# A change to a kernel

A Trainium2 kernel in Tile for eight cores. Each change is traced through the code before it is run; then its result is given, and at the end why.

## The inputs

From the reference program:

~~~python
D_MODEL = 1024
BATCH = 1
SEQ = 1024
DEPTH = 2
GRID_W = 64
CTX_LEN = 256
N_MIXERS = 2
MIXER_MLA = 0
MIXER_CONV = 1
N_HEADS = 8
QK_NOPE = 128
QK_ROPE = 64
V_HEAD = 128
Q_LORA = 256
KV_LORA = 128
CONV_W = 3
D_FF = ((8 * D_MODEL + 3 * 256 - 1) // (3 * 256)) * 256
ROPE_THETA = 10000.0
NORM_EPS = 1e-6
Q_BLOCK = 128
ATTN_SCALE = 1.0 / math.sqrt(QK_NOPE + QK_ROPE)
N_MLA_LAYERS = (DEPTH + N_MIXERS - 1) // N_MIXERS
N_CONV_LAYERS = DEPTH // N_MIXERS
kernel_name = "hybrid_mla_shortconv_dit_block"
_drawn_inputs = setup_float32
def setup_float32(seed: int = 0) -> dict:
    key = jax.random.key(0)
    ks = jax.random.split(key, 24)
    f32 = jnp.float32
    def nrm(k, shape, scale):
        return jax.random.normal(k, shape, f32) * scale
    def gain(k, shape):
        return 1.0 + 0.02 * jax.random.normal(k, shape, f32)
    d = D_MODEL
    return {
        "x": nrm(ks[0], (BATCH, SEQ, d), 1.0),
        "c": nrm(ks[1], (BATCH, d), 1.0),
        "ctx": nrm(ks[2], (BATCH, CTX_LEN, d), 1.0),
        "c_ctx": nrm(ks[3], (d,), 1.0),
        "ada_w": nrm(ks[4], (DEPTH, d, 6 * d), 0.5 * d ** -0.5),
        "ada_b": nrm(ks[5], (DEPTH, 6 * d), 0.02),
        "norm_mix": gain(ks[6], (DEPTH, d)),
        "norm_ffn": gain(ks[7], (DEPTH, d)),
        "mla_w_dq": nrm(ks[8], (N_MLA_LAYERS, d, Q_LORA), d ** -0.5),
        "mla_q_norm": gain(ks[9], (N_MLA_LAYERS, Q_LORA)),
        "mla_w_uq": nrm(ks[10], (N_MLA_LAYERS, Q_LORA, N_HEADS * (QK_NOPE + QK_ROPE)), Q_LORA ** -0.5),
        "mla_w_dkv": nrm(ks[11], (N_MLA_LAYERS, d, KV_LORA + QK_ROPE), d ** -0.5),
        "mla_kv_norm": gain(ks[12], (N_MLA_LAYERS, KV_LORA)),
        "mla_w_ukv": nrm(ks[13], (N_MLA_LAYERS, KV_LORA, N_HEADS * (QK_NOPE + V_HEAD)), KV_LORA ** -0.5),
        "mla_w_o": nrm(ks[14], (N_MLA_LAYERS, N_HEADS * V_HEAD, d), (N_HEADS * V_HEAD) ** -0.5),
        "conv_w_in": nrm(ks[15], (N_CONV_LAYERS, d, 3 * d), d ** -0.5),
        "conv_w": nrm(ks[16], (N_CONV_LAYERS, CONV_W, d), CONV_W ** -0.5),
        "conv_w_out": nrm(ks[17], (N_CONV_LAYERS, d, d), d ** -0.5),
        "ffn_w_gate": nrm(ks[18], (DEPTH, d, D_FF), d ** -0.5),
        "ffn_w_up": nrm(ks[19], (DEPTH, d, D_FF), d ** -0.5),
        "ffn_w_down": nrm(ks[20], (DEPTH, D_FF, d), D_FF ** -0.5),
        "final_norm": gain(ks[21], (d,)),
    }
def setup_float32(seed=0):
    import zlib
    import numpy as np
    out = dict(_drawn_inputs(seed))
    spreads = {}
    factors = {'ctx': 6.91,
     'norm_mix': 4.946,
     'norm_ffn': 6.331,
     'mla_q_norm': 8.0,
     'mla_kv_norm': 8.0,
     'final_norm': 2.752}
    for name, (base, spread) in spreads.items():
        noise = np.random.default_rng([zlib.crc32(name.encode()), seed]).standard_normal(out[name].shape)
        drawn = base * np.exp(spread * noise) if base else spread * noise
        out[name] = __import__('jax').numpy.asarray(drawn.astype(out[name].dtype))
    for name, factor in factors.items():
        out[name] = (out[name] * factor).astype(out[name].dtype)
    return out
def setup_inputs():
    return {k: jnp.asarray(v).astype(jnp.bfloat16) for k, v in setup_float32(0).items()}
~~~

## The kernel

This version passes the check below. Parts that the changes do not touch are left out, as marked.

~~~python
import math
import numpy as np
from concourse import bass, mybir
from concourse.masks import make_identity
from concourse.replica_groups import (
    PhysicalAddress,
    get_dma_mask_from_physical,
    logical_to_physical_core_id,
)
A8 = ("core_a", "core_b", "hbm")
DT = mybir.dt
F32, BF, HF = DT.float32, DT.bfloat16, DT.float16
ALU = mybir.AluOpType
AF = mybir.ActivationFunctionType
AX = mybir.AxisListType
PSUM = bass.MemoryType.PSUM
D, T, C, H, FF = 1024, 128, 32, 8, 2816
TC = T + C
NKEY = 8 * TC
SCALE = 1.0 / math.sqrt(192.0)
EPS = 1e-6
GROUPS = [list(range(8))]
def input_shard_spec():
    return {
        "x": (None, A8, None),
        "ctx": (None, A8, None),
        "c": (None, A8),
        "c_ctx": (A8,),
        "ada_w": (None, A8, None),
        "ffn_w_gate": (None, None, "hbm"),
        "ffn_w_up": (None, None, "hbm"),
        "ffn_w_down": (None, "hbm", None),
    }
def rope_tables():
    n = np.arange(1024)
    freqs = (10000.0 ** (-np.arange(16, dtype=np.float64) / 16)).astype(np.float32)
    row = (n // 64).astype(np.float32)[:, None] * freqs
    col = (n % 64).astype(np.float32)[:, None] * freqs
    cos = np.concatenate([np.cos(row), np.cos(row), np.cos(col), np.cos(col)], 1).T
    sin = np.concatenate([-np.sin(row), np.sin(row), -np.sin(col), np.sin(col)], 1).T
# ... lines 41 to 49 left out
def kernel(tc, ins, outs):
# ... lines 51 to 54 left out
    SYNC = mybir.DependencyInfo(mybir.DependencyClass.Sync, mybir.DependencyReason.DATA)
    def after(dma, other):
        tc.add_manual_dep(dma.ins, other.ins.name, SYNC, reason="order of DMA queue")
    with ExitStack() as es:
        es.enter_context(tc.manual_schedule(engines=None))
        const = es.enter_context(tc.sbuf_pool(name="const", bufs=1))
        acts = es.enter_context(tc.sbuf_pool(name="acts", bufs=1))
        wk = es.enter_context(tc.sbuf_pool(name="wk", bufs=2))
        wk1 = es.enter_context(tc.sbuf_pool(name="wk1", bufs=1))
        ws = es.enter_context(tc.sbuf_pool(name="ws", bufs=9))
        es2 = es.enter_context(ExitStack())
        early = es2.enter_context(tc.sbuf_pool(name="early", bufs=1))
        cc2 = const.tile([128, 2], BF, name="cc2")
        aw0 = early.tile([128, 2048], BF, name="aw0")
        xrow = early.tile([128, 1024], BF, name="xrow")
        crow = early.tile([32, 1024], BF, name="crow")
        prmA = early.tile([96, 128], BF, name="prmA")
        prmB = early.tile([67, 128], BF, name="prmB")
        wdkv = early.tile([128, 8, 192], BF, name="wdkv")
        tab = early.tile([128, 448], HF, name="tab")
        wdq = early.tile([128, 8, 256], BF, name="wdq")
        wuq = early.tile([128, 2, 1536], BF, name="wuq")
        wukv = early.tile([128, 2048], BF, name="wukv")
# ... lines 78 to 88 left out
        ev0 = early.tile([128, 9, 32], F32, name="ev0")
        ev1 = acts.tile([128, 8, 32], F32, name="ev1")
        kvall = acts.tile([128, 2, 8, TC], HF, name="kvall")
# ... lines 92 to 95 left out
        idn = const.tile([128, 128], BF, name="idn")
        make_identity(nc, idn[:])
        ones = const.tile([128, 128], BF, name="ones")
        nc.vector.memset(ones[:], 1.0)
        avg = {n: const.tile([128, 128], BF, name=f"avg{n}") for n in (128, 256, D)}
        zeros = const.tile([128, 512], BF, name="zeros")
        nc.vector.memset(zeros[:], 0.0)
        eps = const.tile([128, 1], F32, name="eps")
        nc.vector.memset(eps[:], EPS)
        idh = const.tile([128, 128], HF, name="idh")
        nc.vector.tensor_copy(out=idh[:], in_=idn[:])
        for n in avg:
            nc.vector.memset(avg[n][:], 1.0 / n)
        ssx = early.tile([128, 4], F32, name="ssx")
        nc.vector.memset(ssx[:], 1.0)
# ... lines 111 to 118 left out
        colA = const.tile([128, 96], F32, name="colA")
        colB = const.tile([128, 67], F32, name="colB")
        mod0 = const.tile([128, 16, 2], F32, name="mod0")
        mod1 = const.tile([128, 80], F32, name="mod1")
# ... lines 123 to 125 left out
        cvd = const.tile([128, 24, 128], BF, name="cvd")
        loads = []
        def chunk(src, nk, ncol):
            t = ws.tile([128, 4096], BF, name="wst", tag="wst")
            v = t[:, 0 : nk * ncol].rearrange("p (k n) -> p k n", k=nk)
            d = nc.sync.dma_start(out=v, in_=src)
            if len(loads) >= 3:
                after(d, loads[-3])
            loads.append(d)
            return v
        def rstd_of(ms, width):
            lnv = wk.tile([128, 160], F32, name="lnv", tag="lnv")
            nc.scalar.activation(lnv[:, 0:width], ms, AF.Ln, bias=eps[:])
            r = wk.tile([128, 160], F32, name="rstd", tag="rstd")
            nc.scalar.activation(r[:, 0:width], lnv[:, 0:width], AF.Exp, scale=-0.5)
            return r[:, 0:width]
        GRP = ((0, 4), (4, 6), (6, 8))
        GRP4 = ((0, 4), (4, 6), (6, 7), (7, 8))
        sq = wk1.tile([128, 8, T], BF, name="sq")
        xab = wk1.tile([128, 8, 130], BF, name="xab")
        def update(x_out, x_in, y, a, b, gate, A, B):
            if a == 0 and A is not None:
                nc.vector.tensor_copy(out=xab[:, :, 128], in_=B)
            for n in range(a, b):
                nc.vector.scalar_tensor_tensor(
                    out=x_out[:, n, :], in0=y(n), scalar=gate[:, n : n + 1], in1=x_in[:, n, :], op0=ALU.mult, op1=ALU.add
                )
            if a == 0 and A is not None:
                for n in range(0, b, 2):
                    nc.gpsimd.tensor_scalar(
                        out=xab[:, n, 0:128], in0=x_out[:, n, :], scalar1=A[:, n : n + 1], scalar2=None, op0=ALU.mult
                    )
            for n in range(a, b, 2):
                if a == 0 and A is not None:
                    nc.scalar.activation(
                        xab[:, n + 1, 0:128], x_out[:, n + 1, :], AF.Identity, scale=A[:, n + 1 : n + 2]
                    )
                m = min(n + 2, b)
                nc.scalar.activation(sq[:, n:m, :], x_out[:, n:m, :], AF.Square)
            if a > 0 and A is not None:
                for n in range(a, b):
                    nc.vector.tensor_scalar(
                        out=xab[:, n, 0:128], in0=x_out[:, n, :], scalar1=A[:, n : n + 1], scalar2=None, op0=ALU.mult
                    )
        FAST = (1, 0, 3, 2, 4, 5, 6, 7)
        def normed(dst, x, A, B, ws_, ps_):
            ss = bank(5)
            def sums(ks):
                for k in ks:
                    nc.tensor.matmul(ss[:, 0:T], lhsT=avg[D][:], rhs=sq[:, k, :], start=k == 0, stop=k == 7)
            for i, k in enumerate(FAST):
                for w_, p_ in zip(ws_, ps_):
# ... lines 178 to 184 left out
                if i == 3:
                    sums(range(4, 8))
            r = rstd_of(ss[:, 0:T], T)
            xr = wk1.tile([128, 8, T], F32, name="xr", tag="xr")
            for k in range(8):
                nc.vector.scalar_tensor_tensor(
                    out=xr[:, k, :], in0=x[:, k, :], scalar=A[:, k : k + 1], in1=r, op0=ALU.mult, op1=ALU.mult
                )
                nc.scalar.activation(dst[:, k, :], xr[:, k, :], AF.Identity, bias=B[:, k : k + 1])
            return r
        def unscaled(p_, r, tag):
            v = p_[:, 0:387].rearrange("p (j t) -> p j t", t=129)
            t = wk1.tile([128, 3, T], F32, name=tag, tag=tag)
            b_ = wk1.tile([128, 3], F32, name=tag + "b", tag=tag + "b")
            nc.vector.tensor_tensor(
                out=t[:], in0=v[:, :, 0:128], in1=r.unsqueeze(1).to_broadcast([128, 3, T]), op=ALU.mult
            )
            nc.vector.tensor_copy(out=b_[:], in_=v[:, :, 128])
            return t, b_
        fresh = []
        def opened(i):
            p_ = bank(i)
            fresh.append(p_)
            return p_
        def first(p_):
            for n, f in enumerate(fresh):
                if f is p_:
                    del fresh[n]
                    return True
            return False
        def first_tiles(outs_, src):
            for k in range(8):
                for p_, c_, w_, j in outs_:
                    nc.tensor.matmul(
                        tilecol(p_, c_), lhsT=w_[:, k, j * 128 : j * 128 + 128], rhs=src[:, k, :],
                        start=first(p_), stop=k == 7, skip_group_check=True,
                    )
        def tilecol(p_, j):
            return p_[:, j * 128 : j * 128 + 128]
        xc = acts.tile([128, 8, T], BF, name="xc")
        xA = acts.tile([128, 8, T], F32, name="xA")
        qabs = acts.tile([128, 8, T], HF, name="qabs")
        qr2 = acts.tile([128, 8, T], HF, name="qr2")
        ckvk = acts.tile([128, 10, 128], HF, name="ckvk")
        oT = acts.tile([128, 8, 128], HF, name="oT")
        qsc = const.tile([128, 2], F32, name="qsc")
        ps = es.enter_context(tc.tile_pool(name="ps", bufs=1, space=PSUM))
        def bank(i, dt=F32):
            return ps.tile(
                [128, 2048 // mybir.dt.size(dt)], dt, name=f"b{i}", tag=f"b{i}_{mybir.dt.size(dt)}", offset=i * 2048
            )
        def busy(n, i, w=512):
            p_ = bank(i)
            for _ in range(n):
                nc.tensor.matmul(p_[:, 0:w], lhsT=ones[:], rhs=zeros[:, 0:w], start=True, stop=True)
        if True:
            ce = early.tile([128, 2], F32, name="ce")
            nc.scalar.activation(ce[:], cc2[:], AF.Exp, scale=-1.0)
            nc.vector.tensor_scalar(out=ce[:], in0=ce[:], scalar1=1.0, scalar2=None, op0=ALU.add)
            cr = early.tile([128, 2], F32, name="cr")
            nc.vector.reciprocal(out=cr[:], in_=ce[:])
            cs = early.tile([128, 2], F32, name="cs")
            nc.vector.tensor_tensor(out=cs[:], in0=cc2[:], in1=cr[:], op=ALU.mult)
            c4 = const.tile([128, 2, 2], BF, name="c4")
            nc.vector.tensor_copy(out=c4[:, :, 0], in_=cs[:])
# ... lines 250 to 258 left out
            snd0 = early.tile([128, 32], F32, name="snd0")
# ... lines 260 to 278 left out
            sqj = early.tile([128, 512], BF, name="sqj")
            sqv = early.tile([128, 512], BF, name="sqv")
            lnx = early.tile([128, 2], F32, name="lnx")
            rx = early.tile([128, 2], F32, name="rx")
            xs = early.tile([128, 1024], HF, name="xs")
            cs_ = early.tile([32, 1024], HF, name="cs_")
            def squares_a(row, n_, c_):
                nc.scalar.activation(sqj[0:n_, :], row[:, 0:512], AF.Square, accum_out=ssx[0:n_, c_ : c_ + 1])
            def squares_v(row, n_, c_):
                nc.vector.scalar_tensor_tensor(
                    out=sqv[0:n_, :], in0=row[:, 512:1024], scalar=1.0, in1=row[:, 512:1024], op0=ALU.mult, op1=ALU.mult,
                    accum_out=ssx[0:n_, c_ + 2 : c_ + 3],
                )
            def total(n_, c_):
                nc.vector.tensor_tensor(
                    out=ssx[0:n_, c_ : c_ + 1], in0=ssx[0:n_, c_ : c_ + 1], in1=ssx[0:n_, c_ + 2 : c_ + 3], op=ALU.add
                )
            def rows_rstd(n_, c_):
                o_ = lnx[0:n_, c_ : c_ + 1]
                nc.scalar.activation(o_, ssx[0:n_, c_ : c_ + 1], AF.Ln, bias=eps[0:n_, :], scale=1.0 / D)
                nc.scalar.activation(rx[0:n_, c_ : c_ + 1], o_, AF.Exp, scale=-0.5)
            squares_a(xrow, 128, 1)
            squares_v(xrow, 128, 1)
# ... lines 302 to 312 left out
            nc.gpsimd.tensor_scalar(
                out=ev0[:, 8, 16:32], in0=ev0[:, 8, 16:32], scalar1=1.0, scalar2=None, op0=ALU.add
            )
            px = bank(7, BF)
# ... lines 317 to 319 left out
            for o_ in (384, 0):
                n_ = 640 if o_ else 384
                nc.vector.tensor_scalar(
                    out=xs[:, o_ : o_ + n_], in0=xrow[:, o_ : o_ + n_], scalar1=rx[:, 1:2], scalar2=None, op0=ALU.mult
                )
            XR = [bank(0, HF), bank(1, HF)]
            for k in (3, 4, 5, 6, 7, 0, 1, 2):
                nc.tensor.transpose(XR[k > 2][:, k * 128 : k * 128 + 128], xs[:, k * 128 : k * 128 + 128], idh[:])
            nc.scalar.activation(cs_[:], crow[:], AF.Identity, scale=rx[0:32, 0:1])
            XRc = bank(2, HF)
            for k in range(8):
                nc.tensor.transpose(XRc[:, k * 32 : k * 32 + 32], cs_[:, k * 128 : k * 128 + 128], idh[0:32, 0:32])
# ... lines 332 to 338 left out
            A0 = early.tile([128, 8, 2], F32, name="A0")
            nc.vector.tensor_tensor(
                out=A0[:], in0=mod0[:, 8:16, :], in1=nmix[0].unsqueeze(2).to_broadcast([128, 8, 2]), op=ALU.mult
            )
            h0 = early.tile([128, 8, TC], HF, name="h0")
            xcr = early.tile([128, 8, 32], F32, name="xcr")
            def h0_tile(k):
                src = XR[k > 2][:, k * 128 : k * 128 + 128]
                if k < 3:
                    nc.vector.tensor_scalar(
                        out=h0[:, k, 0:T], in0=src, scalar1=A0[:, k, 0:1], scalar2=mod0[:, k, 0:1],
                        op0=ALU.mult, op1=ALU.add,
                    )
                else:
                    nc.scalar.activation(h0[:, k, 0:T], src, AF.Identity, bias=mod0[:, k, 0:1], scale=A0[:, k, 0:1])
            for k in (3, 4, 0, 5, 1, 6, 2, 7):
                h0_tile(k)
            nc.vector.tensor_tensor(
                out=xcr[:], in0=XRc, in1=A0[:, :, 1:2].to_broadcast([128, 8, 32]), op=ALU.mult
            )
            nc.vector.tensor_tensor(
                out=h0[:, :, T:TC], in0=xcr[:], in1=mod0[:, 0:8, 1:2].to_broadcast([128, 8, 32]), op=ALU.add
            )
            wkr = early.tile([128, 8, 2, 128], BF, name="wkr")
# ... lines 363 to 371 left out
                    nc.vector.tensor_copy(out=dst[:, :, :, b, :], in_=src[:, :, :, 1 - b, :])
            nc.vector.tensor_copy(out=colB[:, 16:67], in_=pt[:, 16:67])
            pk = [bank(3 + i, F32)[:, 0:160] for i in range(3)]
            KO = (3, 4, 0, 5, 1, 6, 2, 7)
            pq_ = opened(2)
            pq = pq_[:, 0:256].rearrange("p (j t) -> p j t", j=2)
            def q_latent(ks):
                for k in ks:
                    for j in range(2):
                        nc.tensor.matmul(
                            pq[:, j, :], lhsT=wdq[:, k, j * 128 : j * 128 + 128], rhs=h0[:, k, 0:T],
                            start=first(pq_), stop=k == KO[7], skip_group_check=True,
                        )
            for i, k in enumerate(KO):
                nc.tensor.matmul(pk[0], lhsT=wdkv[:, k, 0:128], rhs=h0[:, k, :], start=i == 0, stop=i == 7)
            sqk = wk.tile([128, 160], BF, name="sqk", tag="sqk")
            nc.scalar.activation(sqk[:], pk[0], AF.Square)
            ssk = bank(6, F32)
            for k in range(8):
                nc.tensor.matmul(pk[1], lhsT=wkr[:, k, 0, :], rhs=h0[:, k, :], start=k == 0, stop=k == 7)
                if k == 6:
                    nc.tensor.matmul(ssk[:, 0:TC], lhsT=avg[128][:], rhs=sqk[:], start=True, stop=True)
            for k in range(8):
                nc.tensor.matmul(pk[2], lhsT=wkr[:, k, 1, :], rhs=h0[:, k, :], start=k == 0, stop=k == 7)
            q_latent(KO)
            wukT = early.tile([128, 8, 128], BF, name="wukT")
            pw = bank(1, BF)
            for h in range(8):
                nc.tensor.transpose(pw[:, h * 128 : h * 128 + 128], wukv[:, h * 256 : h * 256 + 128], idn[:])
            rk = rstd_of(ssk[:, 0:TC], TC)
            nc.scalar.copy(out=wukT[:, 0:4, :].rearrange("p h n -> p (h n)"), in_=pw[:, 0:512])
            kvs = early.tile([128, 2, TC], HF, name="kvs")
            t1 = wk.tile([128, 160], F32, name="t1", tag="t1")
            nc.vector.tensor_tensor(out=t1[:], in0=pk[1], in1=tab[:, 0:160], op=ALU.mult)
            t2 = wk.tile([128, 160], F32, name="t2", tag="t2")
            nc.vector.tensor_tensor(out=t2[:], in0=pk[2], in1=tab[:, 160:320], op=ALU.mult)
            nc.vector.scalar_tensor_tensor(
                out=kvs[:, 0, :], in0=pk[0], scalar=kvw, in1=rk, op0=ALU.mult, op1=ALU.mult
            )
            gate1 = nc.vector.tensor_tensor(out=kvs[:, 1, :], in0=t1[:], in1=t2[:], op=ALU.add)
            qa = early.tile([128, 2, 128], HF, name="qa")
            for j in range(2):
                nc.vector.tensor_scalar(
                    out=qa[:, j, :], in0=pq[:, j, :], scalar1=qnw[:, j : j + 1], scalar2=None, op0=ALU.mult
                )
            inc = cc.remote_dma_broadcast_einops(
                kvall[:], kvs[:], remote_sem=cc.sems[1], repeat="R p a f -> S p a R f"
            )
            cc.wait_inc(cc.sems[1], inc, acquire=[kvall[:]])
            aw1 = []
            for a_, b_, n_ in ((0, 2048, 4096), (1, 0, 4096), (1, 4096, 2048)):
                aw1.append(chunk(ins["ada_w"][a_, :, b_ : b_ + n_].unsqueeze(1), 1, n_))
            after(loads[0], gate1)
            wor = ins["mla_w_o"][0].rearrange("(k p) n -> p k n", p=128)
            wo = [chunk(wor[:, j * 4 : j * 4 + 4, :], 4, 1024) for j in range(2)]
            wqr = early.tile([128, 2, 8, 128], BF, name="wqr")
            wuq_h = wuq[:].rearrange("p k (h n) -> p k h n", h=8)
            for g in range(2):
                hs = slice(g * 4, g * 4 + 4)
                eng = nc.gpsimd if g else nc.vector
                for k in range(2):
                    eng.tensor_copy(out=wqr[:, k, hs, 0:64], in_=wuq_h[:, k, hs, 128:192])
                    src = wuq_h[:, k, hs, 128:192].rearrange("p h (g b e) -> p h g b e", g=2, b=2)
                    dst = wqr[:, k, hs, 64:128].rearrange("p h (g b e) -> p h g b e", g=2, b=2)
                    for b in range(2):
                        eng.tensor_copy(out=dst[:, :, :, b, :], in_=src[:, :, :, 1 - b, :])
            for i in range(24):
                nc.gpsimd.tensor_scalar(
                    out=cvd[:, i, :], in0=idn[:], scalar1=cvw[:, i : i + 1], scalar2=None, op0=ALU.mult
                )
            fdg = const.tile([128, 8, 128], BF, name="fdg")
            for i in range(8):
                nc.gpsimd.tensor_scalar(
                    out=fdg[:, i, :], in0=idn[:], scalar1=fnw[:, i : i + 1], scalar2=None, op0=ALU.mult
                )
            qn = [wk.tile([128, 512], HF, name="qn", tag="qn") for _ in range(2)]
            def q_nope(g, p_):
                for i in range(4):
                    h = g * 4 + i
                    for j in range(2):
                        nc.tensor.matmul(
                            p_[:, i * 128 : i * 128 + 128], lhsT=wuq[:, j, h * 192 : h * 192 + 128], rhs=qa[:, j, :],
                            start=j == 0, stop=j == 1,
                        )
                nc.scalar.copy(out=qn[g][:], in_=p_[:])
            def q_rope(g, p_):
                for i in range(4):
                    for j in range(2):
                        nc.tensor.matmul(
                            p_[:, i * 128 : i * 128 + 128], lhsT=wqr[:, j, g * 4 + i, :], rhs=qa[:, j, :],
                            start=j == 0, stop=j == 1,
                        )
                nc.vector.tensor_tensor(
                    out=qr2[:, g * 4 : g * 4 + 4, :],
                    in0=p_[:].rearrange("p (i t) -> p i t", i=4),
                    in1=tab[:, 320:448].unsqueeze(1).to_broadcast([128, 4, 128]),
                    op=ALU.mult,
                )
            def q_absorb(g, p_):
                for i in range(4):
                    nc.tensor.matmul(
                        p_[:, i * 128 : i * 128 + 128], lhsT=wukT[:, g * 4 + i, :], rhs=qn[g][:, i * 128 : i * 128 + 128],
                        start=True, stop=True,
                    )
                nc.scalar.copy(out=qabs[:, g * 4 : g * 4 + 4, :].rearrange("p i t -> p (i t)"), in_=p_[:])
            q_nope(0, bank(4))
            q_rope(0, bank(5))
            q_absorb(0, bank(6))
            nc.scalar.copy(out=wukT[:, 4:8, :].rearrange("p h n -> p (h n)"), in_=pw[:, 512:1024])
            sqq = wk.tile([128, 2, 128], BF, name="sqq", tag="sqq")
            nc.scalar.activation(sqq[:], pq, AF.Square)
            q_nope(1, bank(4))
            q_rope(1, bank(3))
            def q_scale():
                ssq = bank(3, F32)
                for j in range(2):
                    nc.tensor.matmul(ssq[:, 0:1], lhsT=sqq[:, j, :], rhs=avg[256][:, 0:1], start=j == 0, stop=j == 1)
                rq = rstd_of(ssq[:, 0:1], 1)
                nc.vector.tensor_scalar(out=qsc[:, 0:1], in0=rq, scalar1=SCALE, scalar2=None, op0=ALU.mult)
                nc.vector.tensor_scalar(out=qsc[:, 1:2], in0=rq, scalar1=-SCALE, scalar2=None, op0=ALU.mult)
        if True:
            kvT = kvall[:, 0].rearrange("p r t -> p (r t)")
            krT = kvall[:, 1].rearrange("p r t -> p (r t)")
            olq = acts.tile([128, 8, 128], HF, name="olq")
            olT = acts.tile([128, 8, 128], HF, name="olT")
            S, nm, prob, rl, pT, l_, Yb = {}, {}, {}, {}, {}, {}, {}
            def score(h):
                S[h] = ps.tile([128, 1536], F32, name="S", tag=f"S{h % 2}", offset=(h % 2) * 6144)
                for a, n in ((0, 512), (512, 512), (1024, 256)):
                    nc.tensor.matmul(S[h][:, a : a + n], lhsT=qabs[:, h, :], rhs=kvT[:, a : a + n], start=True, stop=False)
                    nc.tensor.matmul(S[h][:, a : a + n], lhsT=qr2[:, h, :], rhs=krT[:, a : a + n], start=False, stop=True)
            def maxi(h):
                mx = wk.tile([128, 1], F32, name="mx", tag="mx")
                nc.vector.tensor_reduce(out=mx[:], in_=S[h][:, 0:NKEY], axis=AX.X, op=ALU.max)
                if h == 0:
                    q_scale()
                nm[h] = wk.tile([128, 1], F32, name="nm", tag="nm")
                nc.vector.tensor_scalar(out=nm[h][:], in0=mx[:], scalar1=qsc[:, 1:2], scalar2=None, op0=ALU.mult)
            def expo(h):
                prob[h] = wk.tile([128, NKEY], HF, name="prob", tag="prob")
                l_[h] = wk.tile([128, 1], F32, name="l", tag="l", bufs=4)
                nc.scalar.activation(
                    prob[h][:], S[h][:, 0:NKEY], AF.Exp, bias=nm[h][:], scale=qsc[:, 0:1], accum_out=l_[h][:]
                )
            def trans(h):
                X = bank(6, HF)
                for i in range(8):
                    nc.tensor.transpose(X[:, i * 128 : i * 128 + 128], prob[h][:, i * 128 : i * 128 + 128], idh[:])
                Yb[h] = bank(7, HF)
                for i in range(2):
                    c0 = 1024 + i * 128
                    nc.tensor.transpose(Yb[h][:, i * 128 : i * 128 + 128], prob[h][:, c0 : c0 + 128], idh[:])
                pT[h] = wk.tile([128, 10, 128], HF, name="pT", tag="pT")
                pf = pT[h][:].rearrange("p a b -> p (a b)")
                nc.vector.tensor_copy(out=pf[:, 0:1024], in_=X[:])
                nc.scalar.copy(out=pf[:, 1024:1280], in_=Yb[h][:, 0:256])
                rl[h] = wk.tile([128, 1], F32, name="rl", tag="rl", bufs=3)
                nc.vector.reciprocal(out=rl[h][:], in_=l_[h][:])
            def pv(h):
                o_ = Yb[h][:, 512:768].bitcast(F32)
                for i in range(10):
                    nc.tensor.matmul(o_, lhsT=pT[h][:, i, :], rhs=ckvk[:, i, :], start=i == 0, stop=i == 9)
                nc.scalar.activation(olq[:, h, :], o_, AF.Identity, scale=rl[h][:])
            def values_a(a, b, pz):
                for h in range(a, b):
                    nc.tensor.transpose(pz[:, (h - a) * 128 : (h - a) * 128 + 128], olq[:, h, :], idh[:])
                nc.vector.tensor_copy(
                    out=olT[:, a:b, :].rearrange("p i t -> p (i t)"), in_=pz[:, 0 : (b - a) * 128]
                )
            def values_b(a, b, po):
                for h in range(a, b):
                    nc.tensor.matmul(
                        po[:, (h - a) * 128 : (h - a) * 128 + 128], lhsT=wukv[:, h * 256 + 128 : h * 256 + 256],
                        rhs=olT[:, h, :], start=True, stop=True,
                    )
                nc.scalar.copy(out=oT[:, a:b, :].rearrange("p i t -> p (i t)"), in_=po[:, 0 : (b - a) * 128])
            score(0)
            nc.scalar.copy(out=xc[:].rearrange("p k t -> p (k t)"), in_=px[:])
            q_absorb(1, bank(5))
            maxi(0)
            ckvk_ps = [(bank(6, HF), 0, 8), (bank(7, HF), 8, 2)]
            for pz, a, n in ckvk_ps:
                for i in range(n):
                    nc.tensor.transpose(pz[:, i * 128 : i * 128 + 128], kvT[:, (a + i) * 128 : (a + i) * 128 + 128], idh[:])
            def ckvk_copy(pz, a, n):
                nc.scalar.copy(out=ckvk[:, a : a + n, :].rearrange("p a b -> p (a b)"), in_=pz[:, 0 : n * 128])
            ckvk_copy(*ckvk_ps[0])
            score(1)
            expo(0)
            ckvk_copy(*ckvk_ps[1])
            snd1 = acts.tile([128, 80], F32, name="snd1")
            def ada2(dst, a, b, o_=0):
                for n in range(a, b):
                    nc.tensor.matmul(
                        dst[:, (n - o_) * 2 : (n - o_) * 2 + 2],
                        lhsT=aw1[n // 32][:, 0, (n % 32) * 128 : (n % 32) * 128 + 128],
                        rhs=c4f[:, 0:2], start=True, stop=True,
                    )
            GI = (0, 0, 0, 0, 1, 1, 2, 2)
            def wo_y(n):
                c0 = (n - GRP[GI[n]][0]) * 128
                return B_[GI[n]][:, c0 : c0 + 128]
            def wo_part(k0, k1, ns):
                for n in ns:
                    for k in range(k0, k1):
                        nc.tensor.matmul(
                            wo_y(n), lhsT=wo[k // 4][:, k % 4, n * 128 : n * 128 + 128],
                            rhs=oT[:, k, :], start=first(B_[GI[n]]), stop=k == 7, skip_group_check=True,
                        )
            A_ = bank(6)
            ada2(A_, 0, 32)
            maxi(1)
            nc.vector.tensor_reduce(
                out=snd1[:, 0:32], in_=A_[:, 0:64].rearrange("p (n b) -> p n b", b=2), axis=AX.X, op=ALU.add
            )
            inc = cc.remote_dma_broadcast_einops(
                ev1[:], snd1[:, 0:32], remote_sem=cc.sems[2], repeat="R p f -> S p R f"
            )
            cc.wait_inc(cc.sems[2], inc, acquire=[ev1[:]])
            for j in range(8):
                if j + 2 < 8:
                    score(j + 2)
                    if j != 5:
                        maxi(j + 2)
                if j < 6:
                    expo(j + 1)
                if j == 6:
                    p2 = bank(1)
                    ada2(p2, 32, 48, 32)
                if j == 7:
                    ada2(p2, 48, 68, 32)
                if j > 0:
                    pv(j - 1)
                if j == 6:
                    values_a(0, 4, bank(0, HF))
                if j == 7:
                    values_b(0, 4, bank(0))
                trans(j)
                if j == 5:
                    maxi(7)
                if j == 6:
                    expo(7)
            B_ = [opened(2)]
            wo_part(0, 4, range(0, 3))
            wo_part(0, 4, range(3, 4))
            B_ += [opened(3), opened(4)]
            values_a(4, 7, bank(0, HF))
            wo_part(0, 4, range(4, 5))
            pv(7)
            values_b(4, 7, bank(0))
            wo_part(0, 4, range(5, 7))
            values_a(7, 8, bank(0, HF))
            wo_part(0, 4, range(7, 8))
            wo_part(4, 7, range(0, 1))
            values_b(7, 8, bank(0))
            wo_part(4, 7, range(1, 5))
            nc.vector.tensor_reduce(out=mod1[:, 0:32], in_=ev1[:].rearrange("p r f -> p f r"), axis=AX.X, op=ALU.add)
            nc.vector.tensor_tensor(out=mod1[:, 0:32], in0=mod1[:, 0:32], in1=colA[:, 16:48], op=ALU.add)
            g1 = [mod1[:, 0:8], mod1[:, 48:56]]
            sh2 = [mod1[:, 8:16], mod1[:, 56:64]]
            g2 = [mod1[:, 24:32], mod1[:, 72:80]]
            sh1_1 = mod1[:, 32:40]
            Affn = const.tile([128, 2, 8], F32, name="Affn")
            Amix = const.tile([128, 8], F32, name="Amix")
            def acol(dst, s, w_):
                nc.vector.scalar_tensor_tensor(out=dst, in0=s, scalar=1.0, in1=w_, op0=ALU.add, op1=ALU.mult)
            acol(Affn[:, 0, :], mod1[:, 16:24], nffn[0])
            for a, b in GRP:
                wo_part(4, 7, range(max(a, 5), b))
                wo_part(7, 8, range(a, b))
                update(xA, xc, wo_y, a, b, g1[0], Affn[:, 0, :], sh2[0])
        es3.close()
        es2.close()
        late = es.enter_context(tc.sbuf_pool(name="late", bufs=1, reuse_waits="tile"))
        def proj(wch, src, a, b, tag):
            y = opened(tag)
            for ks in ((range(4), range(4, 8)) if b - a > 1 else (range(8),)):
                for n in range(a, b):
                    for k in ks:
                        nc.tensor.matmul(
                            tilecol(y, n - a), lhsT=wch[k // 4][:, k % 4, n * 128 : n * 128 + 128], rhs=src[:, k, :],
                            start=first(y), stop=k == 7, skip_group_check=True,
                        )
            return y
        es4 = es.enter_context(ExitStack())
        hP = [late.tile([128, 8, T], BF, name=f"hP{i}") for i in range(2)]
        prt = [late.tile([128, 8, T], BF, name=f"prt{i}") for i in range(2)]
        ebuf = late.tile([128, 10, 16], BF, name="ebuf")
        ev2 = late.tile([128, 8, 48], F32, name="ev2")
        cc = es4.enter_context(
            tc.collective(
                replica_groups=GROUPS,
                shared_outs=[hP[0][:], hP[1][:], prt[0][:], prt[1][:], ebuf[:, 1:9, :], ev2[:]],
                sems=8,
            )
# ... lines 667 to 681 left out
        GN, GS = (3, 4, 4), (0, 3, 7)
        fin = late.tile([128, 8, 1024], BF, name="fin")
        tick = late.tile([1, 8], F32, name="tick")
        def ffn(i, xT, x_out, last, A_next, B_next):
# ... lines 686 to 688 left out
            hT = wk1.tile([128, 8, T], BF, name="hT", tag="hT")
            w, cd = [], []
            def load_w(g):
                cs = slice(GS[g] * 128, (GS[g] + GN[g]) * 128)
                w.append((chunk(wgr[:, :, cs], 8, GN[g] * 128), chunk(wur[:, :, cs], 8, GN[g] * 128)))
            def load_rest(gate=None):
                n_ = len(loads)
                load_w(2)
                if gate is not None:
                    after(loads[n_], gate)
                for g in range(3):
                    cd.append(chunk(wdr[:, g * 4 : min(g * 4 + 4, 11), :], min(4, 11 - g * 4), 1024))
# ... lines 701 to 723 left out
            aT = late.tile([128, 2, 11, T], BF, name="aT", tag="aT")
            tg, bg = unscaled(p0[0], r, "tg")
            tu, bu = unscaled(p0[1], r, "tu")
            sg = wk.tile([128, 512], BF, name="sg", tag="sg")
            for j in range(3):
                nc.scalar.activation(tilecol(sg, j), tg[:, j, :], AF.Silu, bias=bg[:, j : j + 1])
                nc.vector.scalar_tensor_tensor(
                    out=aT[:, 0, j, :], in0=tu[:, j, :], scalar=bu[:, j : j + 1], in1=tilecol(sg, j), op0=ALU.add, op1=ALU.mult
                )
            flip = True
            for g, half in ((1, 0), (0, 1), (1, 1), (2, 1), (2, 0)):
                n = GN[g]
                src = hP[i] if half else hT
                if g == 1 and half == 0:
                    pg, pu = p1
                else:
                    flip = not flip
                    pg, pu = (bank(0), bank(1)) if flip else (bank(6), bank(7))
                    for w_, p_ in zip(w[g], (pg, pu)):
                        for j in range(n):
# ... lines 744 to 751 left out
                sg = wk.tile([128, 512], BF, name="sg", tag="sg")
                nc.scalar.activation(sg[:, 0 : n * 128], pg[:, 0 : n * 128], AF.Silu)
                nc.vector.tensor_tensor(
                    out=aT[:, half, GS[g] : GS[g] + n, :].rearrange("p a b -> p (a b)"),
                    in0=pu[:, 0 : n * 128],
                    in1=sg[:, 0 : n * 128],
                    op=ALU.mult,
                )
            nc.scalar.preload_act_table_set("natural_log_exp_and_others")
# ... lines 761 to 767 left out
            def down(half, n0, n1, tag):
                y = bank(tag)
                for d in range(n0, n1):
                    for k in range(11):
                        nc.tensor.matmul(
                            y[:, (d - n0) * 128 : (d - n0) * 128 + 128],
                            lhsT=cd[k // 4][:, k % 4, d * 128 : d * 128 + 128],
                            rhs=aT[:, half, k, :],
                            start=k == 0,
                            stop=k == 10,
                        )
                return y
            yb = late.tile([128, 8, T], BF, name="yb", tag="yb")
            for p in range(2):
                y = down(1, p * 4, p * 4 + 4, 3 + p)
                yp = yb[:, p * 4 : p * 4 + 4, :].rearrange("p a b -> p (a b)")
                if p:
                    nc.vector.tensor_copy(out=yp, in_=y[:])
                else:
                    nc.scalar.copy(out=yp, in_=y[:])
                to_partner(prt[i][:, p * 4 : p * 4 + 4, :], yb[:, p * 4 : p * 4 + 4, :], sem_p[i * 2 + p])
            for d in range(8):
                nc.vector.scalar_tensor_tensor(
                    out=xT[:, d, :], in0=prt[i][:, d, :], scalar=g2[i][:, d : d + 1], in1=xT[:, d, :],
                    op0=ALU.mult, op1=ALU.add,
                )
            for (a, b), t in zip(GRP4, (2, 3, 4, last)):
# ... lines 795 to 797 left out
        hT = wk1.tile([128, 8, T], BF, name="hT", tag="hT")
        wir = ins["conv_w_in"][0].rearrange("(k p) n -> p k n", p=128)
        pid_v = nc.vector.partition_id()
        z = late.tile([128, 8, 130], BF, name="z")
        nc.vector.memset(ebuf[:, 0, :], 0.0)
        nc.vector.memset(ebuf[:, 9, :], 0.0)
        bt = late.tile([128, 8, 128], BF, name="bt")
        def mm_in(c_, tag):
            p_ = bank(tag)[:].rearrange("p (j t) -> p j t", j=4)
            for j in range(4):
                for k in range(8):
                    nc.tensor.matmul(
                        p_[:, j, :], lhsT=c_[:, k, j * 128 : j * 128 + 128], rhs=hT[:, k, :], start=k == 0, stop=k == 7
                    )
            return p_
# ... lines 813 to 829 left out
        ct = wk1.tile([128, 4, 128], F32, name="ct", tag="ct")
        for j in range(3):
            nc.scalar.activation(ct[:, j, :], tg[:, j, :], AF.Identity, bias=bg[:, j : j + 1])
            nc.vector.scalar_tensor_tensor(
                out=z[:, j, 1:129], in0=tu[:, j, :], scalar=bu[:, j : j + 1], in1=ct[:, j, :], op0=ALU.add, op1=ALU.mult
            )
        nc.scalar.copy(out=ct[:, 3, :], in_=tilecol(q[0], 0))
        nc.vector.tensor_tensor(out=z[:, 3, 1:129], in0=tilecol(q[0], 1), in1=ct[:, 3, :], op=ALU.mult)
        ct = wk1.tile([128, 4, 128], F32, name="ct", tag="ct")
        p_c, p_x = (p_[:].rearrange("p (j t) -> p j t", j=4) for p_ in q[1:])
        nc.scalar.copy(out=ct[:], in_=p_c)
        nc.vector.tensor_tensor(out=z[:, 4:8, 1:129], in0=p_x, in1=ct[:], op=ALU.mult)
        esnd = late.tile([128, 2, 8], BF, name="esnd")
        nc.vector.tensor_copy(out=esnd[:, 0, :], in_=z[:, :, 1])
# ... lines 844 to 848 left out
        for g in range(2):
            p_b = mm_in(cb[g], g)
            nc.scalar.copy(out=bt[:, g * 4 : g * 4 + 4, :], in_=p_b)
        gate2 = nc.vector.tensor_copy(
            out=z[:, :, 0:1], in_=ebuf[:, bass.ds(pid_v, 1), 8:16].rearrange("p o k -> p k o")
# ... lines 854 to 857 left out
        uT = late.tile([128, 8, 128], BF, name="uT")
        for g in range(2):
# ... lines 860 to 869 left out
            nc.vector.tensor_tensor(
                out=uT[:, g * 4 : g * 4 + 4, :], in0=p_u, in1=bt[:, g * 4 : g * 4 + 4, :], op=ALU.mult
            )
        for (a, b), t in zip(GRP4, (2, 3, 4, 0)):
# ... lines 874 to 876 left out
        xfin = late.tile([128, 8, T], BF, name="xfin")
        ffn(1, xA, xfin, 7, None, None)
        after(loads[n_loads + 2], gate2)
        es4.close()
        ysb = late.tile([128, 1024], BF, name="ysb")
        pieces = ((0, 2), (2, 4), (4, 6), (6, 8))
        cc = es.enter_context(tc.collective(replica_groups=GROUPS, shared_outs=[fin[:]], sems=len(pieces)))
        OB = [bank(i) for i in (0, 1, 6, 2)]
        ss = bank(5)
        def rows(k):
            nc.tensor.matmul(tilecol(OB[k // 2], k % 2), lhsT=xfin[:, k, :], rhs=fdg[:, k, :], start=True, stop=True)
        def sums(ks):
            for k in ks:
                nc.tensor.matmul(ss[:, 0:1], lhsT=sq[:, k, :], rhs=avg[D][:, 0:1], start=k == 0, stop=k == 7)
        for k in range(6):
            rows(k)
# ... lines 893 to 895 left out
        sums(range(6, 8))
        r = rstd_of(ss[:, 0:1], 1)
        for p_, (a, b) in enumerate(pieces):
            src = OB[p_][:, 0:256]
            dst = ysb[:, a * 128 : b * 128]
            if p_ % 2:
                nc.scalar.activation(dst, src, AF.Identity, scale=r)
            else:
                nc.vector.tensor_scalar(out=dst, in0=src, scalar1=r, scalar2=None, op0=ALU.mult)
        outr = out[0].rearrange("(r p) f -> p r f", p=128)
        nc.sync.dma_start(out=outr[:, 0, :], in_=ysb[:])
        for sends in ((0, 1, 2, 3),):
            for arm in tc.SwitchCoreId([mybir.EngineType.Pool], n=512):
                rank = arm.logical % 8
                def phys_of(r_):
                    return logical_to_physical_core_id(arm.logical - rank + r_, arm.node_id_4, trn_type="TRN2")
                def mask(r_):
                    return get_dma_mask_from_physical(phys_of(r_), phys_of(0))
# ... lines 914 to 916 left out
                for p_ in sends:
                    cols = slice(pieces[p_][0] * 128, pieces[p_][1] * 128)
                    if rank:
# ... lines 920 to 922 left out
                        )
                    else:
                        cc.wait_inc(
                            cc.sems[p_], sum(bin(mask(r_)).count("1") for r_ in range(1, 8)), acquire=[fin[:, :, cols]]
# ... lines 927 to 930 left out
~~~

## The check

Each version is built for the chip and then run in the instruction-level simulator with its race detector on. The run must end, and the outputs must be finite and agree with the reference within bounds. A version can fail by a data race, a semaphore race, a deadlock, NaN or inf, wrong values, a read of memory that it has not written, or a refusal by the build. The simulator fills memory that was never written with NaN and refuses most reads of bytes that still belong to an earlier tile. Tile gives a tile its slot at its first write; tiles of one tag take their slots in the order in which the code first writes them, while other ready work may be reordered; a deadlock over slots is found when the kernel is built.

## Change 1, to the kernel above

~~~diff
--- before.py
+++ after.py
@@ -474,21 +474,20 @@
                         start=True, stop=True,
                     )
                 nc.scalar.copy(out=qabs[:, g * 4 : g * 4 + 4, :].rearrange("p i t -> p (i t)"), in_=p_[:])
-            q_nope(0, bank(4))
-            q_rope(0, bank(5))
-            q_absorb(0, bank(6))
-            nc.scalar.copy(out=wukT[:, 4:8, :].rearrange("p h n -> p (h n)"), in_=pw[:, 512:1024])
             sqq = wk.tile([128, 2, 128], BF, name="sqq", tag="sqq")
             nc.scalar.activation(sqq[:], pq, AF.Square)
+            q_nope(0, bank(4))
+            nc.scalar.copy(out=wukT[:, 4:8, :].rearrange("p h n -> p (h n)"), in_=pw[:, 512:1024])
+            q_rope(0, bank(5))
+            ssq = bank(7, F32)
+            for j in range(2):
+                nc.tensor.matmul(ssq[:, 0:1], lhsT=sqq[:, j, :], rhs=avg[256][:, 0:1], start=j == 0, stop=j == 1)
+            q_absorb(0, bank(6))
             q_nope(1, bank(4))
             q_rope(1, bank(3))
-            def q_scale():
-                ssq = bank(3, F32)
-                for j in range(2):
-                    nc.tensor.matmul(ssq[:, 0:1], lhsT=sqq[:, j, :], rhs=avg[256][:, 0:1], start=j == 0, stop=j == 1)
-                rq = rstd_of(ssq[:, 0:1], 1)
-                nc.vector.tensor_scalar(out=qsc[:, 0:1], in0=rq, scalar1=SCALE, scalar2=None, op0=ALU.mult)
-                nc.vector.tensor_scalar(out=qsc[:, 1:2], in0=rq, scalar1=-SCALE, scalar2=None, op0=ALU.mult)
+            rq = rstd_of(ssq[:, 0:1], 1)
+            nc.vector.tensor_scalar(out=qsc[:, 0:1], in0=rq, scalar1=SCALE, scalar2=None, op0=ALU.mult)
+            nc.vector.tensor_scalar(out=qsc[:, 1:2], in0=rq, scalar1=-SCALE, scalar2=None, op0=ALU.mult)
         if True:
             kvT = kvall[:, 0].rearrange("p r t -> p (r t)")
             krT = kvall[:, 1].rearrange("p r t -> p (r t)")
@@ -503,8 +502,6 @@
             def maxi(h):
                 mx = wk.tile([128, 1], F32, name="mx", tag="mx")
                 nc.vector.tensor_reduce(out=mx[:], in_=S[h][:, 0:NKEY], axis=AX.X, op=ALU.max)
-                if h == 0:
-                    q_scale()
                 nm[h] = wk.tile([128, 1], F32, name="nm", tag="nm")
                 nc.vector.tensor_scalar(out=nm[h][:], in0=mx[:], scalar1=qsc[:, 1:2], scalar2=None, op0=ALU.mult)
             def expo(h):
@@ -523,8 +520,12 @@
                     nc.tensor.transpose(Yb[h][:, i * 128 : i * 128 + 128], prob[h][:, c0 : c0 + 128], idh[:])
                 pT[h] = wk.tile([128, 10, 128], HF, name="pT", tag="pT")
                 pf = pT[h][:].rearrange("p a b -> p (a b)")
-                nc.vector.tensor_copy(out=pf[:, 0:1024], in_=X[:])
-                nc.scalar.copy(out=pf[:, 1024:1280], in_=Yb[h][:, 0:256])
+                if h == 0:
+                    nc.scalar.copy(out=pf[:, 0:1024], in_=X[:])
+                    nc.vector.tensor_copy(out=pf[:, 1024:1280], in_=Yb[h][:, 0:256])
+                else:
+                    nc.vector.tensor_copy(out=pf[:, 0:1024], in_=X[:])
+                    nc.scalar.copy(out=pf[:, 1024:1280], in_=Yb[h][:, 0:256])
                 rl[h] = wk.tile([128, 1], F32, name="rl", tag="rl", bufs=3)
                 nc.vector.reciprocal(out=rl[h][:], in_=l_[h][:])
             def pv(h):
@@ -547,18 +548,21 @@
                 nc.scalar.copy(out=oT[:, a:b, :].rearrange("p i t -> p (i t)"), in_=po[:, 0 : (b - a) * 128])
             score(0)
             nc.scalar.copy(out=xc[:].rearrange("p k t -> p (k t)"), in_=px[:])
-            q_absorb(1, bank(5))
+            q_absorb(1, bank(7))
             maxi(0)
-            ckvk_ps = [(bank(6, HF), 0, 8), (bank(7, HF), 8, 2)]
-            for pz, a, n in ckvk_ps:
+            def ckvk_trans(pz, a, n):
                 for i in range(n):
                     nc.tensor.transpose(pz[:, i * 128 : i * 128 + 128], kvT[:, (a + i) * 128 : (a + i) * 128 + 128], idh[:])
             def ckvk_copy(pz, a, n):
                 nc.scalar.copy(out=ckvk[:, a : a + n, :].rearrange("p a b -> p (a b)"), in_=pz[:, 0 : n * 128])
-            ckvk_copy(*ckvk_ps[0])
+            ckvk_ps = (bank(6, HF), 0, 8)
+            ckvk_trans(*ckvk_ps)
+            ckvk_copy(*ckvk_ps)
             score(1)
+            ckvk_ps = (bank(7, HF), 8, 2)
+            ckvk_trans(*ckvk_ps)
             expo(0)
-            ckvk_copy(*ckvk_ps[1])
+            ckvk_copy(*ckvk_ps)
             snd1 = acts.tile([128, 80], F32, name="snd1")
             def ada2(dst, a, b, o_=0):
                 for n in range(a, b):
~~~

### Trace

**1. The diff, in order.**
- Hunk 1a: `sqq` (tag `sqq`, reads `pq` in bank 2) moves before `q_nope(0, bank(4))`. The second `wukT` copy (reads `pw`, bank 1) moves between `q_nope(0)` and `q_rope(0)`.
- Hunk 1b: `q_scale` goes. Its two matmuls now write `ssq = bank(7, F32)` instead of `bank(3, F32)`, between `q_rope(0)` and `q_absorb(0)`. `rstd_of(ssq[:, 0:1], 1)` and the two writes of `qsc` follow `q_rope(1, bank(3))`.
- Hunk 2: `maxi(0)` no longer calls `q_scale`.
- Hunk 3: in `trans(0)` only, the copies out of `X` and `Yb` exchange engines.
- Hunk 4: `q_absorb(1, ...)` uses bank 7 instead of 5. The two ckvk blocks are split: bank 6 before `score(1)`, bank 7 after it.

No remote semaphore, shape or SBUF pool changes.

**2. The move of `sqq`.** `pq` covers columns 0 to 255 of `pq_ = opened(2)` and is complete after `q_latent(KO)`. `qa` reads `pq` on VectorE before this point, and `sqq` reads it on ScalarE; both are ordinary tracked reads. `S[0]` covers bytes 0 to 6143, banks 0, 1 and 2, and `score(0)` comes after both reads in program order. Reading `pq` earlier only frees bank 2 sooner.

**3. The `wukT` copy.** It writes heads 4 to 7 from `pw[:, 512:1024]`. `q_absorb(0)` reads `wukT[:, 0:4]`, filled earlier by the first copy, and `q_absorb(1)` reads heads 4 to 7 long after. It still precedes `score(0)`, which takes bank 1. No reader meets unwritten bytes.

**4. Legality of the new operands.** `ssq[:, 0:1]` is one fp32 column, with `lhsT=sqq[:, j, :]` a 128 by 128 BF tile and one column of `avg[256]` moving. At j=0 it starts, at j=1 it stops. These are the removed function's matmuls with a new output. In hunk 3 VectorE reads HF from PSUM (256 columns) and ScalarE reads 1024; the Trainium skill's PSUM page lets both engines read any dtype at element alignment, and both outputs are SBUF. `pf` columns 0 to 1279 are still fully written.

**5. Who holds bank 7 when `ssq` is first written?** `bank(7, F32)` has tag `b7_4` and offset 14336. The earlier holder is `px = bank(7, BF)`, tag `b7_2`, same offset, 1024 BF columns, 2048 bytes: the whole bank. Its writers are in lines left out, but its reader is printed:

`nc.scalar.copy(out=xc[:].rearrange("p k t -> p (k t)"), in_=px[:])`

This stands after `score(0)` in both versions. No printed line copies `px` out earlier. So `px` is live from before the rows are scaled until after `score(0)`, while `ssq` wants its bytes between `q_rope(0)` and `q_absorb(0)`. In the old text `ssq` sat in bank 3, after `q_rope(1, bank(3))` had been evacuated, and bank 7 was next taken by `bank(7, HF)` after the `xc` copy. The overlap is new.

**6. Does the different tag make the two tiles independent?** The addresses are fixed by `offset=i * 2048`, so both name bytes 14336 to 16383. A tile is released only after all its accessors, and the `xc` copy is an accessor of `px`. The first write of `ssq` therefore needs a release that lies ahead in the program.

**7. Can that release come?** Queues under `tc.manual_schedule(engines=None)`, taken in code order:
- TensorE: `q_nope(0)`, `q_rope(0)`, `ssq` j=0, `ssq` j=1, `q_absorb(0)`, `q_nope(1)`, `q_rope(1)`, `score(0)`.
- ScalarE: `sqq`, `qn[0]` copy, `wukT` copy, `qabs` copy of `q_absorb(0)`, `qn[1]` copy, Ln and Exp of `rq`, then the `xc` copy.

`ssq` j=0 waits for the `xc` copy. The `xc` copy stands behind the `qabs` copy, which needs `q_absorb(0)`, behind `ssq` on TensorE. It also stands behind the Ln, which reads `ssq` itself. Both paths close a cycle: `ssq` write, `xc` copy, Ln, `ssq` write. ScalarE is strict FIFO per the Trainium skill's ScalarE queue statement on the PSUM page, so a later copy cannot overtake on the machine.

**8. Could a scheduler hoist the copy?** `xc` is a tile of its own in `acts` and its source is ready early, so free reordering could place the copy before the Ln and break the cycle. The kernel enters a manual schedule and hand-places each instruction, which points to code order. What `engines=None` permits is not shown by a printed line; this leaves a residue of doubt.

**9. What if overlap by offset were not held back?** Then `ssq` would overwrite bytes 0 to 3 of each partition of `px`, which are `xc[:, 0, 0:2]`, and the copy would read bytes owned by another tile. That would be a refused read or damaged values rather than a pass.

**10. The remaining bank 7 users.** `q_absorb(1, bank(7))` comes after the `xc` copy and after the Ln that reads `ssq`; its evacuation to `qabs[:, 4:8]` comes before `bank(7, HF)` of the second ckvk block. That block is evacuated by `ckvk_copy` after `expo(0)`, before `trans(0)` takes `Yb[0]`. Ordered in code order on every engine.

**11. Banks 3 to 6.** `score(1)` covers bytes 6144 to 12287, banks 3 to 5. `q_rope(1)` in 3, `q_nope(1)` in 4 and `q_rope(0)` in 5 are all evacuated by earlier lines. Bank 6 goes from `q_absorb(0)` to ckvk columns 0 to 1023, then to `A_` after its copy. `qsc` is written before `maxi(0)` reads column 1 and `expo(0)` reads column 0. These places hold.

**12. Weighing.** The one fault is bank 7: `ssq` asks for it while `px` awaits a ScalarE copy queued behind consumers of `ssq`. In code order the cycle occurs on every schedule and would be met when slots are assigned at build. A refused read is the lesser possibility, and a hoisted copy the only way through. The forecast is a deadlock.

Verdict before the run: it deadlocks (chance of passing: 14 in 100).

### Result

The version deadlocked.

~~~text
concourse.bass_interp.DeadlockException: Deadlock detected!
Tile b7_473 (needed by I-474, InstMatmult from kernel.py::484) is waiting for a slot of tag 'b7_4' of pool 'ps' (bufs=1); live tiles on the bytes of that tag's free slots: b7_254.
Tile wst_1085 (needed by I-1086, InstDMACopy from kernel.py::131) is waiting for a slot of tag 'wst' (without tag= or offset=, a tile's tag is its name) of pool 'ws' (bufs=9); all of that tag's slots are held by wst_1077, wst_1079, wst_1081, wst_1083, wst_392, wst_394, wst_396, wst_398, wst_400.
If the tiles on a line above must be live at the same time, raise bufs= for their tag or give some of them another tag.
If tiles on the same bytes must be live at the same time, give one of them other bytes, for example with offset= or a larger ring window.
Core 0, ins I-475, InstMatmult from kernel.py::484 deadlocked waiting for instruction I-474, InstMatmult from kernel.py::484 to start in instruction I-475
Core 0, ins I-477, InstMatmult from kernel.py::472 deadlocked waiting for instruction I-475, InstMatmult from kernel.py::484 to start in instruction I-477
Core 0, ins I-478, InstMatmult from kernel.py::472 deadlocked waiting for instruction I-477, InstMatmult from kernel.py::472 to start in instruction I-478
Core 0, ins I-479, InstMatmult from kernel.py::472 deadlocked waiting for instruction I-478, InstMatmult from kernel.py::472 to start in instruction I-479
Core 0, ins I-481, InstTensorCopy from kernel.py::476 deadlocked waiting for instruction I-477, InstMatmult from kernel.py::472 to complete in instruction I-481
Core 0, ins I-481, InstTensorCopy from kernel.py::476 deadlocked waiting for instruction I-479, InstMatmult from kernels/t
~~~

## Trying a fix

Steps 5 to 7 found it: `b7_473`, needed by I-474 at line 484, is `ssq`; live `b7_254` is `px`. The `wst_1085` wait likely follows from that stall. Bank 0 suits `ssq`: `XR[0]` is consumed, and `score(0)` follows the Ln; banks 3 and 6 are retaken before it.

~~~diff
--- before.py
+++ after.py
@@ -480,5 +480,5 @@
             nc.scalar.copy(out=wukT[:, 4:8, :].rearrange("p h n -> p (h n)"), in_=pw[:, 512:1024])
             q_rope(0, bank(5))
-            ssq = bank(7, F32)
+            ssq = bank(0, F32)
             for j in range(2):
                 nc.tensor.matmul(ssq[:, 0:1], lhsT=sqq[:, j, :], rhs=avg[256][:, 0:1], start=j == 0, stop=j == 1)
~~~

With `ssq` in bank 0, its matmul no longer waits for `px`, and `px` leaves bank 7 before `q_absorb(1, bank(7))`. `S[0]` now waits for the Ln, which needs nothing from `score(0)`. The risk is a left-out holder of bank 0, but it would have to end before `score(0)` anyway, and no printed reader of one stands between. A second fault hidden in the split ckvk blocks is possible, though step 10 holds. Chance of passing: 90 in 100.

The patched version passed the check.

The run confirms that `ssq` can take bank 0, so the patch cures the fault; the patched version was not run on a chip. The rest of change 1 stays and passed with it, though no hunk was tested alone. Given up is the freedom of `score(0)` to start before the Ln has read `ssq`. That no left-out tile holds bank 0 was judged without those lines. No other printed place needs mending.

## Why change 1 failed

The rule, from the code and the message: a tile at a fixed offset takes its slot only after the earlier tile on those bytes is released, whatever its tag. Before the change, `q_scale` ran inside `maxi(0)`, after the `xc` copy, and put `ssq` in bank 3. Bank 7 was next asked for only after that copy.

On a chip. The build stops while the instructions are being ordered, so no program exists and nothing reaches a chip.

The trace in hindsight. Steps 5 to 7 decided it, and they hold: `px` outlives the request for bank 7, and both paths from its copy return to `ssq`.

Step 5 leaned on left-out writers of `px`, and step 8 left open what `engines=None` permits. The result settles step 8 for this case: the `xc` copy was not moved ahead in time. It also settles step 9: the build held the overlap back rather than let it overwrite. The patched version passed with only the bank of `ssq` changed, so the other placements in steps 10 and 11 stood the check beside it.

To carry over. When a tile at a fixed offset is moved in the code or to other bytes, find the last use of the earlier tile on those bytes, under any tag, and check that nothing this use waits for, by data, slot or queue order, leads back to the first write of the new tile.
